# A change to a kernel

A Trainium2 kernel in Tile. Each change is traced through the code before it is run; then its result is given, and at the end why.

## The inputs

From the reference program:

~~~python
D_MODEL = 1024
BATCH = 1
SEQ = 2048
DEPTH = 1
GRID_W = 64
CTX_LEN = 256
ATT_HEADS = D_MODEL // 256
ATT_QK_DIM = 64
ATT_V_DIM = 2 * ATT_QK_DIM
ATT_WIDTH = ATT_HEADS * ATT_V_DIM
ATT_QK_WIDTH = ATT_HEADS * 2 * ATT_QK_DIM
LRU_WIDTH = D_MODEL - ATT_WIDTH
LRU_BLOCKS = 8
LRU_BLOCK_DIM = LRU_WIDTH // LRU_BLOCKS
LRU_C = 8.0
CONV_W = 4
CONV_LEFT = CONV_W // 2
IN_WIDTH = 2 * ATT_QK_WIDTH + ATT_WIDTH + 2 * LRU_WIDTH
FFN_HIDDEN = int(math.ceil(8 * D_MODEL / 3 / 256)) * 256
N_MOD = 6
Q_BLOCK = 128
ROPE_BASE = 10000.0
ROPE_FREQS = ATT_QK_DIM // 4
ATT_SCALE = ATT_QK_DIM ** -0.5
DEEPNORM_ALPHA = (2 * DEPTH) ** 0.25
DEEPNORM_BETA = (8 * DEPTH) ** -0.25
LN_EPS = 1e-6
RMS_EPS = 1e-5
kernel_name = 'hybrid_diffattn_rglru_block'
_first_inputs = setup_inputs
_narrow_inputs = setup_inputs
~~~

The reference program's inputs, by name, type and shape:

~~~text
x: float32 [1, 2048, 1024]
c: float32 [1, 1024]
ctx: float32 [1, 256, 1024]
c_ctx: float32 [1024]
w_ada: float32 [1, 1024, 6144]
b_ada: float32 [1, 6144]
w_in: float32 [1, 1024, 2560]
lam_q: float32 [1, 2, 64]
lam_k: float32 [1, 2, 64]
subln_g: float32 [1, 128]
conv_w: float32 [1, 4, 512]
conv_b: float32 [1, 512]
lru_w_gates: float32 [1, 2, 2, 8, 64, 64]
lru_b_gates: float32 [1, 2, 2, 8, 64]
lru_lambda: float32 [1, 2, 512]
w_out: float32 [1, 1024, 1024]
ln1_g: float32 [1, 1024]
ln1_b: float32 [1, 1024]
w_ffn_in: float32 [1, 1024, 5632]
w_ffn_out: float32 [1, 2816, 1024]
ln2_g: float32 [1, 1024]
ln2_b: float32 [1, 1024]
~~~

## The kernel

This version passes the check below. Parts that the changes do not touch are left out, as marked.

~~~python
import math
from contextlib import ExitStack
import numpy as np
import concourse.bass as bass
import concourse.tile as tile
from concourse import mybir
from concourse.masks import make_identity
from concourse._compat import with_exitstack
F32 = mybir.dt.float32
F32R = mybir.dt.float32r
AF = mybir.ActivationFunctionType
ALU = mybir.AluOpType
AX = mybir.AxisListType
PSUM = bass.MemoryType.PSUM
DRAM = bass.MemoryType.DRAM
P = 128
D = 1024
T = 2048
TC = 256
TA = T + TC
KD = D // P
NH = 4
NB = T // 512
NKT = TA // P
FH = 2816
NJ = FH // P
ALPHA = 2.0 ** 0.25
LN_EPS = 1e-6
RMS_EPS = 1e-5
# ... lines 30 to 32 left out
C_C = 0
# ... lines 34 to 39 left out
N_PRM = C_SUB + 1
@with_exitstack
def kernel_body(ctx: ExitStack, tc: tile.TileContext, x, cx, prm_d, w_ada, b_ada, w_in, lqk,
                      w_g, w_out, ln_d, w1, w2, cos_d, sin_d, out, dbg=None):
    nc = tc.nc
    V, S, G, PE = nc.vector, nc.scalar, nc.gpsimd, nc.tensor
    def as32(a):
        return a.bitcast(F32) if a.dtype == F32R else a
    def dma(o, i):
        nc.sync.dma_start(out=as32(o), in_=as32(i))
    dram = ctx.enter_context(tc.tile_pool(name="dram", bufs=1, space=DRAM))
    u_d = [dram.tile([P, TA], F32, tag=f"u{c}", name=f"u_d{c}") for c in range(4)]
    g_d = [dram.tile([P, T], F32, tag=f"g{c}", name=f"g_d{c}") for c in range(4)]
    hs_d = [dram.tile([P, T], F32, tag=f"hs{c}", name=f"hs_d{c}") for c in range(4)]
# ... lines 54 to 62 stand in the diff
    cp = ctx.enter_context(tc.tile_pool(name="cp", bufs=1))
    sm = ctx.enter_context(tc.tile_pool(name="sm", bufs=4))
    prm = cp.tile([P, N_PRM], F32, tag="prm", name="prm")
    dma(prm, prm_d)
    lqkb = cp.tile([P, 2, 2, 64], F32, tag="lqkb", name="lqkb")
    dma(lqkb, lqk.partition_broadcast(P))
    ident = cp.tile([P, P], F32, tag="ident", name="ident")
    make_identity(nc, ident)
    ones = cp.tile([P, 2], F32, tag="ones", name="ones")
# ... lines 72 to 81 stand in the diff
        t = sm.tile([P, n], F32, tag=f"{tag}t", name="rs_t")
        if wide:
            V.tensor_scalar(a, v, FMAX * 2.0 ** -64, 2.0 ** 64, ALU.min, ALU.mult)
            V.tensor_scalar(a, a, 1.0 / P, eps, ALU.mult, ALU.add)
            S.activation(y, a, AF.Sqrt, scale=2.0 ** -20)
            V.reciprocal(y, y)
            V.tensor_scalar(y, y, 2.0 ** -10, None, ALU.mult)
        else:
            V.tensor_scalar(a, v, eps, None, ALU.add)
            S.activation(y, a, AF.Sqrt)
            V.reciprocal(y, y)
        V.tensor_mul(t, a, y)
        V.tensor_mul(t, t, y)
        V.tensor_scalar(t, t, -0.5, 1.5, ALU.mult, ALU.add)
        V.tensor_mul(y, y, t)
        if wide:
            V.tensor_scalar(t, v, FMAX * 2.0 ** -64, None, ALU.is_le)
            V.tensor_mul(y, y, t)
        return y
    def ln_stats(src, mv, i):
        st = sm.tile([P, 2, 6], F32, tag="st", name="st")
        for g in range(2):
            V.bn_stats(st[:, g, :], src[:, g * 512:(g + 1) * 512])
        V.bn_aggr(mv[:, :, i], st)
    def mm3(ps, lh, ll, rh, rl, start, stop):
        PE.matmul(ps, lhsT=lh, rhs=rh, start=start, stop=False)
        PE.matmul(ps, lhsT=lh, rhs=rl, start=False, stop=False)
        PE.matmul(ps, lhsT=ll, rhs=rh, start=False, stop=stop)
    blocks = {"c": (T, TC), 0: (0, 512), 1: (512, 512), 2: (1024, 512), 3: (1536, 512)}
# ... lines 111 to 125 stand in the diff
                    dma(wa, w_ada[t * P:(t + 1) * P, 0:2 * D])
                    for n in range(4):
                        PE.matmul(pm[n][:2], lhsT=sc[:, t, :], rhs=wa[:, n * 512:(n + 1) * 512],
                                  start=(t == 0), stop=(t == KD - 1))
                mrow = ap_.tile([2, 2 * D], F32, tag="mrow", name="mrow", bufs=1)
                pt = psum("aux", "pmt")
                for n in range(4):
                    (V.tensor_copy if n % 2 else S.copy)(mrow[:, n * 512:(n + 1) * 512], pm[n][:2])
                    for i in range(4 * n, 4 * n + 4):
                        PE.transpose(pt[:, 2 * i:2 * i + 2], mrow[:, i * P:(i + 1) * P], ident[:2, :2])
# ... lines 136 to 181 stand in the diff
                ht = hts[b]
# ... lines 183 to 214 stand in the diff
                    xt = norm(order[n + 1])
# ... lines 216 to 232 stand in the diff
            e = cp.tile([P, 8], F32, tag="spe", name="spe")
            acc = cp.tile([P, 8], F32, tag="spacc", name="spacc")
            s_ = cp.tile([P, 8], F32, tag="sps", name="sps")
            V.tensor_scalar(nl, lam, -1.0, None, ALU.mult)
            V.tensor_tensor(e, lam, nl, ALU.max)
            S.activation(e, e, AF.Exp, scale=-1.0)
# ... lines 239 to 253 left out
            def lru(c):
                big = lambda nm: lp.tile([P, TA], F32, tag="big", name=nm, bufs=6)
                ub = lp.tile([P, T + TC + 5], F32, tag="big", name="ub", bufs=6)
# ... lines 257 to 261 left out
                gr = lp.tile([P, 4, P], F32, tag="ul", name="gr", bufs=1)
# ... lines 263 to 286 left out
                    uh = lp.tile([P, 512], F32R, tag="uh", name="uh", bufs=1)
                    ul = lp.tile([P, 512], F32R, tag="ul", name="ul", bufs=1)
# ... lines 289 to 296 left out
                HW = TA // 2
# ... lines 298 to 301 left out
                        ab = lp.tile([P, 2, HW], F32, tag="big", name="ab", bufs=6)
# ... lines 303 to 332 left out
            def lru_out(c):
                hs = lp.tile([P, T], F32, tag="big", name="hs", bufs=6)
                gg = lp.tile([P, T], F32, tag="big", name="gg", bufs=6)
                dma(hs, hs_d[c])
                dma(gg, g_d[c])
                S.activation(gg, gg, AF.Gelu_apprx_tanh)
                yield
                V.tensor_tensor(hs, hs, gg, ALU.mult)
                yield
                yh = lp.tile([P, T], F32R, tag="big", name="yh", bufs=6)
                yl = lp.tile([P, T], F32R, tag="big", name="yl", bufs=6)
# ... lines 344 to 379 stand in the diff
            bg = chain()
            state = {"hold": False, "g_done": False, "end": False}
            def pump(n):
                for _ in range(n):
                    if state["end"] or (state["hold"] and not state["g_done"]):
                        return
                    try:
                        if next(bg) == "drained":
                            state["hold"] = True
# ... lines 389 to 425 stand in the diff
                S.copy(hi, kf)
                G.tensor_tensor(lo, kf, hi.bitcast(F32), ALU.subtract)
                dst = k_d[c] if kind == "k" else q_d[c]
# ... lines 429 to 452 stand in the diff
    V.tensor_tensor(lamp, lqkb[:, 0], lqkb[:, 1], ALU.mult)
    V.tensor_reduce(lamb, lamp, AX.X, ALU.add)
    S.activation(lamb, lamb, AF.Exp)
    nlam = cp.tile([P, 1], F32, tag="nlam", name="nlam")
    sig = cp.tile([P, 1], F32, tag="sig", name="sig")
    V.tensor_tensor(nlam, lamb[:, 0:1], lamb[:, 1:2], ALU.subtract)
    V.tensor_scalar(nlam, nlam, LAM_INIT, -1.0, ALU.add, ALU.mult)
    V.tensor_scalar(nlam, nlam, 1.0e30, -1.0e30, ALU.min, ALU.max)
    V.tensor_scalar(sig, nlam, -1.0, None, ALU.mult)
    V.tensor_tensor(sig, sig, nlam, ALU.max)
# ... lines 463 to 470 stand in the diff
        def load_k(h, m):
            t = kp.tile([P, TA], F32R, tag="k", name="k", bufs=3)
            for part in range(2):
                dma(t[64 * part:64 * part + 64], k_d[h][part, 64 * m:64 * m + 64, :])
# ... lines 475 to 480 left out
        def load_q(h, b):
            t = kp.tile([P, 2, 2, 512], F32R, tag="q", name="q", bufs=2)
            for part in range(2):
                src = q_d[h][part, :, b * 512:(b + 1) * 512].rearrange("(m p) t -> p m t", p=64)
                for r in range(2):
                    dma(t[64 * r:64 * r + 64, :, part, :], src)
            qst[h, b] = t
        ath = {}
        def s_slots(h, b):
            if b == 0:
                load_k(h, 0)
# ... lines 492 to 498 stand in the diff
                es = []
                for m in range(2):
                    et = ep.tile([P, TA], F32, tag=f"e{m}", name=f"e{m}", bufs=3)
                    es.append(et)
                    for cc in range(3):
                        ps = psS.tile([P, 2, 512], F32, tag="s", name="ps_s")
                        for part in range(2):
                            for j in range(2):
                                c0 = (2 * cc + j) * 384
                                PE.matmul(ps[:, j, :384], lhsT=q[:, m, part, qt * P:(qt + 1) * P],
                                          rhs=kst[h, m][:, c0:c0 + 384], start=(part == 0), stop=(part == 1))
# ... lines 510 to 512 left out
                        if cc == 2:
                            V.tensor_reduce(nm[:, m:m + 1], mp[:, 3 * m:3 * m + 3], AX.X, ALU.min)
# ... lines 515 to 521 stand in the diff
                G.tensor_scalar(es[1], es[1], rr, 1.0, ALU.mult, ALU.mult)
                for g in range(3):
                    a = ep.tile([P, 768], F32, tag="a", name="a", bufs=16)
                    G.tensor_tensor(a, es[0][:, g * 768:(g + 1) * 768], es[1][:, g * 768:(g + 1) * 768], ALU.add)
                    ath[h, b, qt, g] = a
        def av_steps(h, b):
# ... lines 528 to 531 left out
            pend = None
            def av(j, ah, al):
                v = vst[h, j // 6]
                vh, vl = v[:, 0, j % 6], v[:, 1, j % 6]
# ... lines 536 to 538 left out
            for j in range(NKT):
# ... lines 540 to 549 left out
                pend = (j, ah, al)
                yield
            av(*pend)
            oh = ep.tile([P, 512], F32R, tag="oh", name="oh", bufs=2)
            ol = ep.tile([P, 512], F32R, tag="ol", name="ol", bufs=2)
            sq = ep.tile([P, 512], F32, tag="sq", name="sq", bufs=1)
# ... lines 556 to 568 stand in the diff
        avq = []
        def av_pump(n):
            while n > 0 and avq:
                try:
                    next(avq[0])
# ... lines 574 to 577 left out
        for n, (h, b) in enumerate(hb):
            if n + 1 < len(hb):
                load_q(*hb[n + 1])
            for s, _ in enumerate(s_slots(h, b)):
                if s == LAG and n > 0:
                    avq.append(av_steps(*hb[n - 1]))
                if avq:
                    credit += 19.0 / 24.0
                    while credit >= 1.0:
                        av_pump(1)
# ... lines 588 to 670 stand in the diff
            ln_stats(xt, mv, 0)
            rs = rsqrt(mv[:, 1], 1, LN_EPS, "l1")
# ... lines 673 to 684 stand in the diff
                ps = psX.tile([P, 512], F32, tag="x", name="ps_x")
                for i in range(4):
                    PE.transpose(ps[:, i * P:(i + 1) * P], xs[i][:, k * P:(k + 1) * P], ident)
                hf = tp.tile([P, 512], F32, tag="hf", name="hf4", bufs=2)
                S.activation(hf, ps, AF.Identity, bias=mod2[:, k:k + 1], scale=mod2[:, 8 + k:9 + k])
                hh = tp.tile([P, 512], F32R, tag="hh", name="hh", bufs=2)
                hl = tp.tile([P, 512], F32R, tag="hl", name="hl", bufs=2)
                S.copy(hh, hf)
# ... lines 693 to 826 stand in the diff
                src = t.bitcast(F32) if t.dtype == F32R else t
                dma(ap[i], src)
def _layout(i):
    f = lambda n: np.asarray(i[n])
    cc = np.stack([f("c")[0], f("c_ctx")]).reshape(2, KD, P).transpose(2, 1, 0).reshape(P, 16)
# ... lines 832 to 837 left out
    prm = np.concatenate([cc, bada, cw, cb, bg, lam, sub], axis=1)
    t = np.arange(T)
    row, col = (t // 64).astype(np.float32), (t % 64).astype(np.float32)
# ... lines 841 to 857 left out
def kernel(**inputs):
# ... lines 859 to 862 left out
    for name, a in _layout(inputs).items():
        a = np.ascontiguousarray(a)
        arrays[f"in_{name}"] = a
        args.append(nc.dram_tensor(f"in_{name}", a.shape, mybir.dt.from_np(a.dtype), kind="ExternalInput").ap())
# ... lines 867 to 871 left out
~~~

## The check

Each version is built for the chip and then run in the instruction-level simulator with its race detector on. The run must end, and the outputs must be finite and agree with the reference within bounds. A version can fail by a data race, a semaphore race, a deadlock, NaN or inf, wrong values, a read of memory that it has not written, or a refusal by the build. The simulator fills memory that was never written with NaN and refuses most reads of bytes that still belong to an earlier tile. Tile gives a tile its slot at its first write; tiles of one tag take their slots in the order in which the code first writes them, while other ready work may be reordered; a deadlock over slots is found when the kernel is built.

## Change 1, to the kernel above

~~~diff
--- before.py
+++ after.py
@@ -54,9 +54,8 @@
     k_d = [dram.tile([2, P, TA], F32R, tag=f"k{h}", name=f"k_d{h}") for h in range(NH)]
     q_d = [dram.tile([2, P, T], F32R, tag=f"q{h}", name=f"q_d{h}") for h in range(NH)]
     v_d = [dram.tile([2, P, NKT, P], F32R, tag=f"v{h}", name=f"v_d{h}") for h in range(NH)]
-    o_d = [dram.tile([2, P, T], F32R, tag=f"o{h}", name=f"o_d{h}") for h in range(NH)]
-    y_d = [dram.tile([2, P, T], F32R, tag=f"y{c}", name=f"y_d{c}") for c in range(4)]
-    ht_d = [dram.tile([P, 2, KD, 512], F32R, tag=f"ht{b}", name=f"ht_d{b}") for b in range(2)]
+    oy_d = [dram.tile([P, 2, 8, 512], F32R, tag=f"oy{b}", name=f"oy_d{b}") for b in range(NB)]
+    ht_d = [dram.tile([P, 2, KD, 512], F32R, tag=f"ht{b}", name=f"ht_d{b}") for b in range(3)]
     h2_d = [dram.tile([P, 2, KD, 512], F32R, tag=f"h2{b}", name=f"h2_d{b}") for b in range(NB)]
     x1_d = [dram.tile([P, D], F32, tag=f"x1{i}", name=f"x1_d{i}") for i in range(16)]
     mod_d = dram.tile([4, D], F32, tag="mod", name="mod_d")
@@ -72,10 +71,11 @@
     V.memset(ones, 1.0)
     neg1 = cp.tile([P, 1], F32, tag="neg1", name="neg1")
     V.memset(neg1, -1.0)
+    silc = cp.tile([P, KD], F32, tag="silc", name="silc")
     mod1 = cp.tile([P, 16, 2], F32, tag="mod1", name="mod1")
     mod2 = cp.tile([P, 16], F32, tag="mod2", name="mod2")
-    s0all = cp.tile([P, NH, 16], F32, tag="s0all", name="s0all")
-    ssall = cp.tile([P, NH, 16], F32, tag="ssall", name="ssall")
+    s0b = [cp.tile([P, NH, 4], F32, tag=f"s0b{b}", name=f"s0b{b}") for b in range(NB)]
+    ssb = [cp.tile([P, NH, 4], F32, tag=f"ssb{b}", name=f"ssb{b}") for b in range(NB)]
     def rsqrt(v, n, eps, tag, wide=False):
         a = sm.tile([P, n], F32, tag=f"{tag}a", name="rs_a")
         y = sm.tile([P, n], F32, tag=f"{tag}y", name="rs_y")
@@ -111,15 +111,30 @@
     with ExitStack() as s12:
         pp = s12.enter_context(tc.tile_pool(name="pp", bufs=4, space=PSUM))
         hp = s12.enter_context(tc.tile_pool(name="hp", bufs=2))
+        wp = s12.enter_context(tc.tile_pool(name="wp", bufs=4))
+        rp = s12.enter_context(tc.tile_pool(name="rp", bufs=2))
         def psum(tag, name):
             return pp.tile([P, 512], F32, tag=tag, name=name)
+        def new_ht():
+            return hp.tile([P, 2, KD, 512], F32R, tag="ht", name="ht")
+        def raw_w(c):
+            raw = wp.tile([P, KD, P], F32, tag="wraw", name="wraw", bufs=2)
+            dma(raw, w_in[c])
+            return raw
+        def prep_w(c):
+            raw = raw_w(c)
+            w = wp.tile([P, 2, KD, P], F32R, tag="w", name="w")
+            S.copy(w[:, 0], raw)
+            V.tensor_tensor(w[:, 1], raw, w[:, 0].bitcast(F32), ALU.subtract)
+            return w
         hts = {}
         with ExitStack() as s1:
-            xp = s1.enter_context(tc.tile_pool(name="xp", bufs=4))
+            xp = s1.enter_context(tc.tile_pool(name="xp", bufs=5))
             with ExitStack() as s0:
                 ap_ = s0.enter_context(tc.tile_pool(name="ada", bufs=3))
                 sc = ap_.tile([P, KD, 2], F32, tag="sc", name="sc", bufs=1)
                 S.activation(sc.rearrange("p a b -> p (a b)"), prm[:, C_C:C_C + 16], AF.Silu)
+                V.tensor_copy(silc, sc[:, :, 0])
                 pm = [psum("proj", f"pm{n}") for n in range(4)]
                 for t in range(KD):
                     wa = ap_.tile([P, 2 * D], F32, tag="wa", name="wa")
@@ -136,46 +151,60 @@
                 V.tensor_tensor(mod1, pt[:, :32].rearrange("p (a b) -> p a b", b=2),
                                 prm[:, C_BADA:C_BADA + 16].unsqueeze(2).to_broadcast([P, 16, 2]), ALU.add)
                 V.tensor_scalar(mod1[:, 8:16, :], mod1[:, 8:16, :], 1.0, None, ALU.add)
-            wp = s1.enter_context(tc.tile_pool(name="wp", bufs=1))
-            wu = wp.tile([P, 2, 4, KD, P], F32R, tag="wu", name="wu")
-            wv = wp.tile([P, 2, 4, KD, P], F32R, tag="wv", name="wv")
-            def load_w1(dst, i, c):
-                raw = xp.tile([P, KD, P], F32, tag="wraw", name="wraw", bufs=2)
-                dma(raw, w_in[c])
-                S.copy(dst[:, 0, i], raw)
-                G.tensor_tensor(dst[:, 1, i], raw, dst[:, 0, i].bitcast(F32), ALU.subtract)
+            vp = s1.enter_context(tc.tile_pool(name="vp", bufs=1))
+            wv = vp.tile([P, 2, 4, KD, P], F32R, tag="wv", name="wv")
+            def ada_rest():
+                for n in range(8):
+                    acc = vp.tile([P, 512], F32, tag="acc", name="adacc")
+                    for t2 in range(4):
+                        wa = vp.tile([P, 2, 512], F32, tag="wa", name="adaw", bufs=2)
+                        dma(wa, w_ada[t2 * 256:(t2 + 1) * 256, 2 * D + n * 512:2 * D + (n + 1) * 512]
+                            .rearrange("(t p) n -> p t n", p=P))
+                        for i in range(2):
+                            t = 2 * t2 + i
+                            if t == 0:
+                                V.tensor_scalar(acc, wa[:, 0], silc[:, 0:1], None, ALU.mult)
+                            else:
+                                V.scalar_tensor_tensor(acc, wa[:, i], silc[:, t:t + 1], acc, ALU.mult, ALU.add)
+                        yield
+                    ps = psum("aux", "ps_ada")
+                    PE.matmul(ps[:1], lhsT=ones[:, 0:1], rhs=acc, start=True, stop=True)
+                    row = vp.tile([1, 512], F32, tag="row", name="row")
+                    S.copy(row, ps[:1])
+                    dma(mod_d[n // 2:n // 2 + 1, (n % 2) * 512:(n % 2 + 1) * 512], row)
+                    yield
+            ada = ada_rest()
+            def ada_pump(n):
+                for _ in range(n):
+                    next(ada, None)
             def norm(b):
                 src = cx if b == "c" else x[blocks[b][0]:blocks[b][0] + 512]
                 n = blocks[b][1] // P
-                mv = xp.tile([P, 2, n], F32, tag="mv", name="mv", bufs=2)
+                mv = sm.tile([P, 2, 4], F32, tag="mv", name="mv", bufs=2)
                 xt = []
                 for i in range(n):
-                    t = xp.tile([P, D], F32, tag="x", name="x", bufs=5)
+                    t = xp.tile([P, D], F32, tag="x", name="x")
                     dma(t, src[i * P:(i + 1) * P])
                     ln_stats(t, mv, i)
                     xt.append(t)
-                rs = rsqrt(mv[:, 1], n, LN_EPS, "ln")
+                rs = rsqrt(mv[:, 1, :n], n, LN_EPS, "ln")
                 for i in range(n):
                     V.tensor_scalar(xt[i], xt[i], mv[:, 0, i:i + 1], rs[:, i:i + 1], ALU.subtract, ALU.mult)
                 return xt
             def lift(b, xt):
                 W = blocks[b][1]
                 w = 1 if b == "c" else 0
-                if b == "c":
-                    ht = hp.tile([P, 2, KD, TC], F32R, tag="htc", name="htc", bufs=1)
-                else:
-                    ht = hp.tile([P, 2, KD, 512], F32R, tag="ht", name="ht")
-                hts[b] = ht
+                ht = hts[b] = new_ht()
                 for k in range(KD):
                     ps = psum("aux", "ps_t")
                     for i, t in enumerate(xt):
                         PE.transpose(ps[:, i * P:(i + 1) * P], t[:, k * P:(k + 1) * P], ident)
-                    hf = xp.tile([P, W], F32, tag="hf", name="hf", bufs=2)
+                    hf = rp.tile([P, W], F32, tag="sh", name="hf")
                     S.activation(hf, ps[:, :W], AF.Identity, bias=mod1[:, k, w:w + 1],
                                  scale=mod1[:, 8 + k, w:w + 1])
-                    V.tensor_copy(ht[:, 0, k, :], hf)
-                    V.tensor_tensor(ht[:, 1, k, :], hf, ht[:, 0, k, :].bitcast(F32), ALU.subtract)
-                if b in (0, 1):
+                    V.tensor_copy(ht[:, 0, k, :W], hf)
+                    V.tensor_tensor(ht[:, 1, k, :W], hf, ht[:, 0, k, :W].bitcast(F32), ALU.subtract)
+                if b in (0, 1, 2):
                     dma(ht_d[b], ht)
             def proj_u(b):
                 t0, W = blocks[b]
@@ -183,32 +212,33 @@
                 for c in range(4):
                     ps = psum("proj", "ps_u")
                     for k in range(KD):
-                        mm3(ps[:, :W], wu[:, 0, c, k], wu[:, 1, c, k], ht[:, 0, k], ht[:, 1, k], k == 0, k == KD - 1)
-                    uo = xp.tile([P, W], F32, tag="uo", name="uo", bufs=2)
+                        mm3(ps[:, :W], wu[c][:, 0, k], wu[c][:, 1, k], ht[:, 0, k, :W], ht[:, 1, k, :W],
+                            k == 0, k == KD - 1)
+                    uo = rp.tile([P, W], F32, tag="kf", name="uo")
                     S.copy(uo, ps[:, :W])
                     dma(u_d[c][:, t0:t0 + W], uo)
+                    ada_pump(1)
             def proj_v(b):
                 t0, W = blocks[b]
                 ht = hts[b]
-                for i2 in range(W // 256):
-                    vh = xp.tile([P, 2, 512], F32R, tag="vh", name="vh", bufs=2)
-                    vl = xp.tile([P, 2, 512], F32R, tag="vl", name="vl", bufs=2)
-                    for i in range(2):
-                        ps = psum("proj", "ps_v")
-                        sl = slice((2 * i2 + i) * P, (2 * i2 + i + 1) * P)
-                        for k in range(KD):
-                            mm3(ps, ht[:, 0, k, sl], ht[:, 1, k, sl], wv[:, 0, :, k], wv[:, 1, :, k],
-                                k == 0, k == KD - 1)
-                        S.copy(vh[:, i], ps)
-                        V.tensor_tensor(vl[:, i], ps, vh[:, i].bitcast(F32), ALU.subtract)
-                    kt = t0 // P + 2 * i2
+                for i in range(W // P):
+                    vh = rp.tile([P, 512], F32R, tag="hi", name="vh")
+                    vl = rp.tile([P, 512], F32R, tag="lo", name="vl")
+                    ps = psum("proj", "ps_v")
+                    sl = slice(i * P, (i + 1) * P)
+                    for k in range(KD):
+                        mm3(ps, ht[:, 0, k, sl], ht[:, 1, k, sl], wv[:, 0, :, k], wv[:, 1, :, k],
+                            k == 0, k == KD - 1)
+                    S.copy(vh, ps)
+                    V.tensor_tensor(vl, ps, vh.bitcast(F32), ALU.subtract)
+                    kt = t0 // P + i
                     for h in range(NH):
-                        dma(v_d[h][0, :, kt:kt + 2, :], vh[:, :, h * P:(h + 1) * P])
-                        dma(v_d[h][1, :, kt:kt + 2, :], vl[:, :, h * P:(h + 1) * P])
-            order = [0, 1, "c", 2, 3]
+                        dma(v_d[h][0, :, kt, :], vh[:, h * P:(h + 1) * P])
+                        dma(v_d[h][1, :, kt, :], vl[:, h * P:(h + 1) * P])
+                    ada_pump(2)
+            order = [0, 1, 2, "c", 3]
             xt = norm(order[0])
-            for i in range(4):
-                load_w1(wu, i, 12 + i)
+            wu = [prep_w(12 + c) for c in range(4)]
             lift(order[0], xt)
             for n, b in enumerate(order):
                 if n + 1 < len(order):
@@ -216,17 +246,15 @@
                 proj_u(b)
                 if n == 0:
                     for i in range(4):
-                        load_w1(wv, i, 8 + i)
-                if n + 1 < len(order) and n != 2 and n != 1:
+                        raw = raw_w(8 + i)
+                        S.copy(wv[:, 0, i], raw)
+                        V.tensor_tensor(wv[:, 1, i], raw, wv[:, 0, i].bitcast(F32), ALU.subtract)
                     lift(order[n + 1], xt)
-                    proj_v(b)
-                else:
-                    proj_v(b)
-                    if n + 1 < len(order):
-                        lift(order[n + 1], xt)
+                proj_v(b)
+                if 0 < n and n + 1 < len(order):
+                    lift(order[n + 1], xt)
+            ada_pump(100)
         with ExitStack() as s2:
-            wp = s2.enter_context(tc.tile_pool(name="w2p", bufs=3))
-            rp = s2.enter_context(tc.tile_pool(name="rp", bufs=2))
             lp = s2.enter_context(tc.tile_pool(name="lp", bufs=1))
             lam = prm[:, C_LAM:C_LAM + 8]
             nl = cp.tile([P, 8], F32, tag="nl", name="nl")
@@ -344,36 +372,13 @@
                 S.copy(yh, hs)
                 yield
                 G.tensor_tensor(yl, hs, yh.bitcast(F32), ALU.subtract)
-                dma(y_d[c][0], yh)
-                yield
-                dma(y_d[c][1], yl)
-            def ada_rest():
-                sc = lp.tile([P, KD], F32, tag="sc2", name="sc2")
-                S.activation(sc, prm[:, C_C:C_C + 16:2], AF.Silu)
-                for n in range(8):
-                    acc = lp.tile([P, 512], F32, tag="uh", name="adacc", bufs=1)
-                    for t2 in range(2):
-                        wa = lp.tile([P, 4, 512], F32, tag="big", name="adaw", bufs=6)
-                        dma(wa, w_ada[t2 * 512:(t2 + 1) * 512, 2 * D + n * 512:2 * D + (n + 1) * 512]
-                            .rearrange("(t p) n -> p t n", p=P))
-                        for t in range(4):
-                            if t2 + t == 0:
-                                V.tensor_scalar(acc, wa[:, 0], sc[:, 0:1], None, ALU.mult)
-                            else:
-                                V.scalar_tensor_tensor(acc, wa[:, t], sc[:, 4 * t2 + t:4 * t2 + t + 1], acc,
-                                                       ALU.mult, ALU.add)
-                            if t % 2:
-                                yield
-                    ps = psum("aux", "ps_ada")
-                    PE.matmul(ps[:1], lhsT=ones[:, 0:1], rhs=acc, start=True, stop=True)
-                    row = lp.tile([1, 512], F32, tag="ul", name="row", bufs=1)
-                    S.copy(row, ps[:1])
-                    dma(mod_d[n // 2:n // 2 + 1, (n % 2) * 512:(n % 2 + 1) * 512], row)
+                for part, t in ((0, yh), (1, yl)):
+                    for b in range(NB):
+                        dma(oy_d[b][:, part, 4 + c, :], t[:, b * 512:(b + 1) * 512])
                     yield
             def chain():
                 for c in range(4):
                     yield from lru(c)
-                yield from ada_rest()
                 yield "drained"
                 for c in range(4):
                     yield from lru_out(c)
@@ -389,37 +394,31 @@
                     except StopIteration:
                         state["end"] = True
             tabs = {}
-            def load_tabs(half):
-                ct = rp.tile([P, 1024], F32, tag="ct", name="ct", bufs=1)
-                st = rp.tile([P, 1024], F32, tag="st_", name="st_", bufs=1)
-                dma(ct, cos_d[:, half * 1024:(half + 1) * 1024])
-                dma(st, sin_d[:, half * 1024:(half + 1) * 1024])
-                tabs["c"], tabs["s"] = ct, st
-            def prep_w(c):
-                raw = wp.tile([P, KD, P], F32, tag="wraw", name="wraw", bufs=1)
-                dma(raw, w_in[c])
-                wh = wp.tile([P, KD, P], F32R, tag="wh", name="wh")
-                wl = wp.tile([P, KD, P], F32R, tag="wl", name="wl")
-                S.copy(wh, raw)
-                G.tensor_tensor(wl, raw, wh.bitcast(F32), ALU.subtract)
-                return wh, wl
+            def load_tabs(b):
+                ct = rp.tile([P, 512], F32, tag="ct", name="ct")
+                st = rp.tile([P, 512], F32, tag="st_", name="st_")
+                dma(ct, cos_d[:, b * 512:(b + 1) * 512])
+                dma(st, sin_d[:, b * 512:(b + 1) * 512])
+                tabs[b] = ct, st
+            def load_ht(b):
+                hts[b] = new_ht()
+                dma(hts[b], ht_d[b])
             def proj(kind, c, b, w):
                 t0, W = blocks[b]
                 ht = hts[b]
                 ps = psum("proj", "ps_p")
                 for k in range(KD):
-                    mm3(ps[:, :W], w[0][:, k], w[1][:, k], ht[:, 0, k], ht[:, 1, k], k == 0, k == KD - 1)
+                    mm3(ps[:, :W], w[:, 0, k], w[:, 1, k], ht[:, 0, k, :W], ht[:, 1, k, :W], k == 0, k == KD - 1)
                 kf = rp.tile([P, W], F32, tag="kf", name="kf", bufs=2)
                 S.copy(kf, ps[:, :W])
                 if kind == "g":
                     dma(g_d[c][:, t0:t0 + W], kf)
                     return
                 if b != "c":
-                    r0 = t0 % 1024
                     sh = rp.tile([P, W], F32, tag="sh", name="sh", bufs=2)
                     V.stream_shuffle(sh, kf, SWAP)
-                    G.tensor_tensor(kf, kf, tabs["c"][:, r0:r0 + W], ALU.mult)
-                    V.tensor_tensor(sh, sh, tabs["s"][:, r0:r0 + W], ALU.mult)
+                    G.tensor_tensor(kf, kf, tabs[b][0], ALU.mult)
+                    V.tensor_tensor(sh, sh, tabs[b][1], ALU.mult)
                     V.tensor_tensor(kf, kf, sh, ALU.add)
                 hi = rp.tile([P, W], F32R, tag="hi", name="hi", bufs=2)
                 lo = rp.tile([P, W], F32R, tag="lo", name="lo", bufs=2)
@@ -429,24 +428,26 @@
                 dma(dst[0, :, t0:t0 + W], hi)
                 dma(dst[1, :, t0:t0 + W], lo)
             base = {"q": 0, "k": 4, "g": 16}
-            sweeps = [(k, c, [2, 3] + (["c"] if k == "k" else [])) for k in "kgq" for c in range(4)]
-            sweeps += [(k, c, [0, 1]) for k in "gkq" for c in range(4)]
-            load_tabs(1)
-            ws = [prep_w(base[sweeps[0][0]] + sweeps[0][1])]
-            for n, (kind, c, bl) in enumerate(sweeps):
-                if n + 1 < len(sweeps):
-                    ws.append(prep_w(base[sweeps[n + 1][0]] + sweeps[n + 1][1]))
-                if n == 12:
-                    for b in (0, 1):
-                        hts[b] = hp.tile([P, 2, KD, 512], F32R, tag="ht", name="ht")
-                        dma(hts[b], ht_d[b])
-                    load_tabs(0)
-                if n == 16:
+            plan = [("k", ["c", 3], [3], None), ("g", [3, 2], [], 2), ("q", [3, 2], [2], None),
+                    ("k", [2, 0], [0], 0), ("g", [0, 1], [], 1), ("q", [0, 1], [1], None), ("k", [1], [], None)]
+            chunks = [(kind, c) for kind, *_ in plan for c in range(4)]
+            ws = [prep_w(base[chunks[0][0]] + chunks[0][1])]
+            n = 0
+            for kind, bl, tb, hb_ in plan:
+                if hb_ is not None:
+                    load_ht(hb_)
+                for b in tb:
+                    load_tabs(b)
+                for c in range(4):
+                    n += 1
+                    if n < len(chunks):
+                        ws.append(prep_w(base[chunks[n][0]] + chunks[n][1]))
+                    w = ws.pop(0)
+                    for b in bl:
+                        proj(kind, c, b, w)
+                        pump(7)
+                if kind == "g" and 0 in bl:
                     state["g_done"] = True
-                w = ws.pop(0)
-                for b in bl:
-                    proj(kind, c, b, w)
-                    pump(8)
             pump(10 ** 6)
     lamb = cp.tile([P, 2], F32, tag="lamb", name="lamb")
     lamp = cp.tile([P, 2, 64], F32, tag="lamp", name="lamp")
@@ -463,8 +464,8 @@
     V.tensor_scalar(sig, sig, 1.0, None, ALU.max)
     V.reciprocal(sig, sig)
     with ExitStack() as s3:
+        ep = s3.enter_context(tc.tile_pool(name="ep", bufs=2))
         kp = s3.enter_context(tc.tile_pool(name="kp", bufs=1))
-        ep = s3.enter_context(tc.tile_pool(name="ep", bufs=2))
         psS = s3.enter_context(tc.tile_pool(name="psS", bufs=2, space=PSUM))
         psT = s3.enter_context(tc.tile_pool(name="psT", bufs=2, space=PSUM))
         kst, vst, qst = {}, {}, {}
@@ -492,7 +493,6 @@
                 load_k(h, 1)
             q = qst[h, b]
             for qt in range(4):
-                ti = 4 * b + qt
                 mp = sm.tile([P, 6], F32, tag="mp", name="mp")
                 nm = sm.tile([P, 2], F32, tag="nm", name="nm")
                 ss = sm.tile([P, 2], F32, tag="ss", name="ss")
@@ -515,7 +515,7 @@
                             S.activation(et, et, AF.Exp, bias=nm[:, m:m + 1], scale=-1.0,
                                          accum_out=ss[:, m:m + 1])
                         yield
-                V.tensor_copy(s0all[:, h, ti:ti + 1], ss[:, 0:1])
+                V.tensor_copy(s0b[b][:, h, qt:qt + 1], ss[:, 0:1])
                 rr = sm.tile([P, 1], F32, tag="rr", name="rr")
                 V.reciprocal(rr, ss[:, 1:2])
                 V.scalar_tensor_tensor(rr, rr, nlam, ss[:, 0:1], ALU.mult, ALU.mult)
@@ -556,13 +556,13 @@
             S.copy(oh, po)
             S.activation(sq, po, AF.Square, scale=sig)
             V.tensor_tensor(ol, po, oh.bitcast(F32), ALU.subtract)
-            dma(o_d[h][0, :, b * 512:(b + 1) * 512], oh)
-            dma(o_d[h][1, :, b * 512:(b + 1) * 512], ol)
+            dma(oy_d[b][:, 0, h, :], oh)
+            dma(oy_d[b][:, 1, h, :], ol)
             yield
             pss = psT.tile([P, 512], F32, tag="pt", name="pss", bufs=3)
             for qt in range(4):
                 PE.matmul(pss[:, qt:qt + 1], lhsT=sq[:, qt * P:(qt + 1) * P], rhs=ones[:, 0:1], start=True, stop=True)
-            V.tensor_copy(ssall[:, h, 4 * b:4 * b + 4], pss[:, :4])
+            V.tensor_copy(ssb[b][:, h, :], pss[:, :4])
         hb = [(h, b) for h in range(NH) for b in range(NB)]
         load_q(*hb[0])
         LAG = 6
@@ -588,83 +588,77 @@
                         credit -= 1.0
         avq.append(av_steps(*hb[-1]))
         av_pump(10 ** 6)
+    fe = ctx.enter_context(tc.tile_pool(name="fe", bufs=1, side="right"))
     with ExitStack() as s4:
         wp = s4.enter_context(tc.tile_pool(name="w4", bufs=1))
-        op = s4.enter_context(tc.tile_pool(name="op", bufs=2))
         tp = s4.enter_context(tc.tile_pool(name="tp", bufs=2))
         psW = s4.enter_context(tc.tile_pool(name="psW", bufs=3, space=PSUM))
         psX = s4.enter_context(tc.tile_pool(name="psX", bufs=2, space=PSUM))
-        bm = tp.tile([P, D], F32, tag="x", name="bm", bufs=4)
-        g1b = tp.tile([P, D], F32, tag="x", name="g1b", bufs=4)
+        xtile = lambda nm: tp.tile([P, D], F32, tag="x", name=nm, bufs=4)
+        bm, g1b = xtile("bm"), xtile("g1b")
         dma(g1b, mod_d[0:1, :].partition_broadcast(P))
         dma(bm, b_ada[2 * D:3 * D].partition_broadcast(P))
         dma(mod2, mod_d[1:3, :].rearrange("a (t p) -> p (a t)", p=P))
-        lg = wp.tile([P, D], F32, tag="lg", name="lg")
-        lb = wp.tile([P, D], F32, tag="lb", name="lb")
-        dma(lg, ln_d[0].partition_broadcast(P))
-        dma(lb, ln_d[1].partition_broadcast(P))
         V.tensor_tensor(g1b, g1b, bm, ALU.add)
         V.tensor_tensor(mod2, mod2, prm[:, C_BADA + 24:C_BADA + 40], ALU.add)
         V.tensor_scalar(mod2[:, 8:16], mod2[:, 8:16], 1.0, None, ALU.add)
         gs = cp.tile([P, 1], F32, tag="gs", name="gs")
         V.tensor_scalar(gs, prm[:, C_SUB:C_SUB + 1], 1.0 - LAM_INIT, None, ALU.mult)
-        f = cp.tile([P, NH * 16], F32, tag="hf_", name="hf_")
-        i0 = cp.tile([P, NH * 16], F32, tag="hi0", name="hi0")
-        ssf = ssall.rearrange("p a b -> p (a b)")
-        V.reciprocal(i0, s0all.rearrange("p a b -> p (a b)"))
         rsig = cp.tile([P, 1], F32, tag="rsig", name="rsig")
         V.reciprocal(rsig, sig)
-        V.tensor_scalar(f, i0, rsig, 2.0 ** -32, ALU.mult, ALU.mult)
-        V.tensor_scalar(f, f, 2.0 ** 63, None, ALU.min)
-        V.tensor_tensor(ssf, ssf, f, ALU.mult)
-        V.scalar_tensor_tensor(ssf, ssf, 2.0 ** 63, f, ALU.min, ALU.mult)
-        rh = rsqrt(ssf, NH * 16, RMS_EPS, "hd", wide=True)
-        rhs_ = cp.tile([P, NH * 16], F32, tag="rhs_", name="rhs_")
-        V.tensor_tensor(rhs_, rh, i0, ALU.mult)
-        woh = wp.tile([P, KD, D], F32R, tag="woh", name="woh")
-        wol = wp.tile([P, KD, D], F32R, tag="wol", name="wol")
+        wo = []
         for k in range(KD):
-            raw = tp.tile([P, D], F32, tag="x", name="woraw", bufs=4)
+            raw = xtile("woraw")
             dma(raw, w_out[k * P:(k + 1) * P, :])
             if k < 4:
                 V.scalar_tensor_tensor(raw, raw, gs, g1b, ALU.mult, ALU.mult)
             else:
                 V.tensor_tensor(raw, raw, g1b, ALU.mult)
-            S.copy(woh[:, k], raw)
-            (V if k % 2 else G).tensor_tensor(wol[:, k], raw, woh[:, k].bitcast(F32), ALU.subtract)
-        ob, yb = {}, {}
-        def load_oy(b):
-            o = op.tile([P, 2, NH, 512], F32R, tag="o", name="o")
-            y = op.tile([P, 2, 4, 512], F32R, tag="y", name="y")
+            w = wp.tile([P, 2, D], F32R, tag=f"wo{k}", name=f"wo{k}")
+            S.copy(w[:, 0], raw)
+            (V if k % 2 else G).tensor_tensor(w[:, 1], raw, w[:, 0].bitcast(F32), ALU.subtract)
+            wo.append(w)
+        lg = wp.tile([P, D], F32, tag="lg", name="lg")
+        lb = wp.tile([P, D], F32, tag="lb", name="lb")
+        dma(lg, ln_d[0].partition_broadcast(P))
+        dma(lb, ln_d[1].partition_broadcast(P))
+        def head_norm(b):
+            n = NH * 4
+            f = sm.tile([P, n], F32, tag="hn_f", name="hn_f")
+            i0 = sm.tile([P, n], F32, tag="hn_i", name="hn_i")
+            ssf = ssb[b].rearrange("p a b -> p (a b)")
+            V.reciprocal(i0, s0b[b].rearrange("p a b -> p (a b)"))
+            V.tensor_scalar(f, i0, rsig, 2.0 ** -32, ALU.mult, ALU.mult)
+            V.tensor_scalar(f, f, 2.0 ** 63, None, ALU.min)
+            V.tensor_tensor(ssf, ssf, f, ALU.mult)
+            V.scalar_tensor_tensor(ssf, ssf, 2.0 ** 63, f, ALU.min, ALU.mult)
+            rh = rsqrt(ssf, n, RMS_EPS, "hd", wide=True)
+            V.tensor_tensor(rh, rh, i0, ALU.mult)
+            return rh
+        def out_tile(b, i, rh, xs):
+            ti = 4 * b + i
+            oy = tp.tile([P, 2, 8, P], F32R, tag="oy", name="oy", bufs=2)
             for part in range(2):
-                for h in range(4):
-                    dma(o[:, part, h], o_d[h][part, :, b * 512:(b + 1) * 512])
-                    dma(y[:, part, h], y_d[h][part, :, b * 512:(b + 1) * 512])
-            ob[b], yb[b] = o, y
-        def out_tile(b, i, xs):
-            ti = 4 * b + i
-            sl = slice(i * P, (i + 1) * P)
-            xt = tp.tile([P, D], F32, tag="x", name="x4", bufs=4)
+                dma(oy[:, part], oy_d[b][:, part, :, i * P:(i + 1) * P])
+            xt = xtile("x4")
             dma(xt, x[ti * P:(ti + 1) * P, :])
             xv = xt.rearrange("p (a b) -> p a b", a=2)
-            G.tensor_scalar(xt, xt, ALPHA, 1.0, ALU.mult, ALU.mult)
+            S.mul(xt, xt, ALPHA)
             for g in range(5):
                 ps = psW.tile([P, 2, 512], F32, tag="w", name="ps_w")
-                src = ob[b] if g < 4 else yb[b]
-                ks = [g] if g < 4 else range(4)
+                ks = [g] if g < 4 else range(4, 8)
                 for kk in ks:
-                    kw = kk if g < 4 else kk + 4
-                    lh, ll = src[:, 0, kk, sl], src[:, 1, kk, sl]
+                    lh, ll = oy[:, 0, kk], oy[:, 1, kk]
                     st, en = kk == ks[0], kk == ks[-1]
                     for hf in range(2):
                         c = slice(hf * 512, (hf + 1) * 512)
-                        PE.matmul(ps[:, hf], lhsT=lh, rhs=woh[:, kw, c], start=st, stop=False)
-                        PE.matmul(ps[:, hf], lhsT=lh, rhs=wol[:, kw, c], start=False, stop=False)
+                        PE.matmul(ps[:, hf], lhsT=lh, rhs=wo[kk][:, 0, c], start=st, stop=False)
+                        PE.matmul(ps[:, hf], lhsT=lh, rhs=wo[kk][:, 1, c], start=False, stop=False)
                     for hf in range(2):
                         c = slice(hf * 512, (hf + 1) * 512)
-                        PE.matmul(ps[:, hf], lhsT=ll, rhs=woh[:, kw, c], start=False, stop=en)
+                        PE.matmul(ps[:, hf], lhsT=ll, rhs=wo[kk][:, 0, c], start=False, stop=en)
                 if g < 4:
-                    V.scalar_tensor_tensor(xv, ps, rhs_[:, 16 * g + ti:16 * g + ti + 1], xv, ALU.mult, ALU.add)
+                    V.scalar_tensor_tensor(xv, ps, rh[:, 4 * g + i:4 * g + i + 1], xv, ALU.mult, ALU.add)
                 else:
                     V.tensor_tensor(xv, ps, xv, ALU.add)
             mv = sm.tile([P, 2, 1], F32, tag="mv4", name="mv4")
@@ -673,12 +667,13 @@
             V.tensor_scalar(xt, xt, mv[:, 0], rs, ALU.subtract, ALU.mult)
             G.tensor_tensor(xt, xt, lg, ALU.mult)
             G.tensor_tensor(xt, xt, lb, ALU.add)
-            dma(x1_d[ti], xt)
             mw = sm.tile([P, 2, 1], F32, tag="mw4", name="mw4")
             ln_stats(xt, mw, 0)
             rs = rsqrt(mw[:, 1], 1, LN_EPS, "l2")
             xh = tp.tile([P, D], F32, tag="xh", name="xh", bufs=5)
             V.tensor_scalar(xh, xt, mw[:, 0], rs, ALU.subtract, ALU.mult)
+            S.mul(xt, xt, ALPHA)
+            dma(x1_d[ti], xt)
             xs.append(xh)
         def lift2(b, xs):
             for k in range(KD):
@@ -693,134 +688,128 @@
                 G.tensor_tensor(hl, hf, hh.bitcast(F32), ALU.subtract)
                 dma(h2_d[b][:, 0, k], hh)
                 dma(h2_d[b][:, 1, k], hl)
-        load_oy(0)
         prev = None
         for b in range(NB):
-            if b + 1 < NB:
-                load_oy(b + 1)
+            rh = head_norm(b)
             xs = []
             for i in range(4):
-                out_tile(b, i, xs)
+                out_tile(b, i, rh, xs)
                 if i == 0 and prev is not None:
                     lift2(b - 1, prev)
             prev = xs
         lift2(NB - 1, prev)
     with ExitStack() as s5:
-        hp = s5.enter_context(tc.tile_pool(name="hp5", bufs=2))
-        wp = s5.enter_context(tc.tile_pool(name="wp5", bufs=2))
-        tp = s5.enter_context(tc.tile_pool(name="tp5", bufs=2))
-        cp5 = s5.enter_context(tc.tile_pool(name="cp5", bufs=1))
+        hp = s5.enter_context(tc.tile_pool(name="hp5", bufs=1))
+        tp = s5.enter_context(tc.tile_pool(name="tp5", bufs=3))
         psA = s5.enter_context(tc.tile_pool(name="psA", bufs=2, space=PSUM))
         psB = s5.enter_context(tc.tile_pool(name="psB", bufs=4, space=PSUM))
-        g2b = cp5.tile([P, D], F32, tag="g2b", name="g2b")
-        lg = cp5.tile([P, D], F32, tag="lg5", name="lg5")
-        lb = cp5.tile([P, D], F32, tag="lb5", name="lb5")
+        h2, w1t, accs = {}, {}, {}
+        def load_h2(tb, s):
+            t = (hp if s else fe).tile([P, 2, KD, 512], F32R, tag="h2", name="h2")
+            dma(t, h2_d[2 * tb + s])
+            h2[tb, s] = t
+        def prep_w1(j):
+            for ab in range(2):
+                raw = fe.tile([P, KD, P], F32, tag="w1r", name="w1r")
+                dma(raw, w1[j, ab])
+                w = fe.tile([P, 2, KD, P], F32R, tag="w1", name="w1_", bufs=3)
+                S.copy(w[:, 0], raw)
+                V.tensor_tensor(w[:, 1], raw, w[:, 0].bitcast(F32), ALU.subtract)
+                w1t[ab] = w
+        load_h2(0, 0)
+        prep_w1(0)
+        load_h2(0, 1)
+        g2b = hp.tile([P, D], F32, tag="g2b", name="g2b")
+        lg = hp.tile([P, D], F32, tag="lg5", name="lg5")
+        lb = hp.tile([P, D], F32, tag="lb5", name="lb5")
         dma(g2b, mod_d[3:4, :].partition_broadcast(P))
         dma(lb, b_ada[5 * D:6 * D].partition_broadcast(P))
         V.tensor_tensor(g2b, g2b, lb, ALU.add)
         dma(lg, ln_d[2].partition_broadcast(P))
         dma(lb, ln_d[3].partition_broadcast(P))
-        h2, w1t, w2t, accs = {}, {}, {}, {}
-        def load_h2(tb, s):
-            t = hp.tile([P, 2, KD, 512], F32R, tag="h2", name="h2")
-            dma(t, h2_d[2 * tb + s])
-            h2[tb, s] = t
-        def prep_w1(j):
-            for ab in range(2):
-                raw = wp.tile([P, KD, P], F32, tag="w1r", name="w1r", bufs=2)
-                dma(raw, w1[j, ab])
-                wh = wp.tile([P, KD, P], F32R, tag="w1h", name="w1h", bufs=3)
-                wl = wp.tile([P, KD, P], F32R, tag="w1l", name="w1l", bufs=3)
-                S.copy(wh, raw)
-                V.tensor_tensor(wl, raw, wh.bitcast(F32), ALU.subtract)
-                w1t[ab] = (wh, wl)
         def prep_w2(j):
-            raw = wp.tile([P, D], F32, tag="w2r", name="w2r", bufs=1)
+            raw = tp.tile([P, D], F32, tag="w2r", name="w2r", bufs=1)
             dma(raw, w2[j * P:(j + 1) * P, :])
-            wh = wp.tile([P, D], F32R, tag="w2h", name="w2h")
-            wl = wp.tile([P, D], F32R, tag="w2l", name="w2l")
-            S.copy(wh, raw)
-            V.tensor_tensor(wl, raw, wh.bitcast(F32), ALU.subtract)
-            return wh, wl
+            G.tensor_tensor(raw, raw, g2b, ALU.mult)
+            w = tp.tile([P, 2, D], F32R, tag="w2", name="w2_")
+            S.copy(w[:, 0], raw)
+            V.tensor_tensor(w[:, 1], raw, w[:, 0].bitcast(F32), ALU.subtract)
+            return w
         def mm1(tb, s, wts, hid):
             h = h2[tb, s]
             pab = []
             for ab in range(2):
                 ps = psA.tile([P, 512], F32, tag=f"ab{ab}", name=f"ps_{ab}")
-                wh, wl = wts[ab]
+                w = wts[ab]
                 for k in range(KD):
-                    mm3(ps, wh[:, k], wl[:, k], h[:, 0, k], h[:, 1, k], k == 0, k == KD - 1)
+                    mm3(ps, w[:, 0, k], w[:, 1, k], h[:, 0, k], h[:, 1, k], k == 0, k == KD - 1)
                 pab.append(ps)
                 yield
-            sa = tp.tile([P, 512], F32, tag="sa", name="sa")
+            sa = tp.tile([P, 512], F32, tag="sa", name="sa", bufs=2)
             S.activation(sa, pab[0], AF.Silu)
             V.tensor_tensor(sa, sa, pab[1], ALU.mult)
             sl = slice(s * 512, (s + 1) * 512)
-            S.copy(hid[0][:, sl], sa)
-            V.tensor_tensor(hid[1][:, sl], sa, hid[0][:, sl].bitcast(F32), ALU.subtract)
-        def mm2_units(tb, j, hid, w):
+            S.copy(hid[:, 0, sl], sa)
+            V.tensor_tensor(hid[:, 1, sl], sa, hid[:, 0, sl].bitcast(F32), ALU.subtract)
+        def load_acc(tb):
             for i in range(8):
-                if j == 0:
-                    accs[tb, i] = tp.tile([P, D], F32, tag="acc", name="acc", bufs=8)
+                accs[tb, i] = tp.tile([P, D], F32, tag="acc", name="acc", bufs=8)
+                dma(accs[tb, i], x1_d[8 * tb + i])
+        def mm2_units(tb, hw, last):
+            for i in range(8):
                 acc = accs[tb, i]
                 sl = slice(i * P, (i + 1) * P)
                 for hf in range(2):
                     c = slice(hf * 512, (hf + 1) * 512)
                     ps = psB.tile([P, 512], F32, tag="f", name="ps_f")
-                    PE.matmul(ps, lhsT=hid[0][:, sl], rhs=w[0][:, c], start=True, stop=False)
-                    PE.matmul(ps, lhsT=hid[0][:, sl], rhs=w[1][:, c], start=False, stop=False)
-                    PE.matmul(ps, lhsT=hid[1][:, sl], rhs=w[0][:, c], start=False, stop=True)
-                    if j == 0:
-                        S.copy(acc[:, c], ps)
-                    else:
-                        V.tensor_tensor(acc[:, c], ps, acc[:, c], ALU.add)
+                    for n, (hid, w) in enumerate(hw):
+                        PE.matmul(ps, lhsT=hid[:, 0, sl], rhs=w[:, 0, c], start=(n == 0), stop=False)
+                        PE.matmul(ps, lhsT=hid[:, 0, sl], rhs=w[:, 1, c], start=False, stop=False)
+                        PE.matmul(ps, lhsT=hid[:, 1, sl], rhs=w[:, 0, c], start=False, stop=(n == len(hw) - 1))
+                    V.tensor_tensor(acc[:, c], ps, acc[:, c], ALU.add)
                     yield
-                if j == NJ - 1:
+                if last:
                     finish(tb, i)
         def finish(tb, i):
-            ti = 8 * tb + i
             acc = accs[tb, i]
-            xt = tp.tile([P, D], F32, tag="x1", name="x1", bufs=2)
-            dma(xt, x1_d[ti])
-            V.tensor_tensor(acc, acc, g2b, ALU.mult)
-            V.scalar_tensor_tensor(acc, xt, ALPHA, acc, ALU.mult, ALU.add)
             mv = sm.tile([P, 2, 1], F32, tag="mv5", name="mv5")
             ln_stats(acc, mv, 0)
             rs = rsqrt(mv[:, 1], 1, LN_EPS, "l5")
-            V.tensor_scalar(xt, acc, mv[:, 0], rs, ALU.subtract, ALU.mult)
-            G.tensor_tensor(xt, xt, lg, ALU.mult)
-            G.tensor_tensor(xt, xt, lb, ALU.add)
-            dma(out[ti * P:(ti + 1) * P, :], xt)
-        load_h2(0, 0)
-        load_h2(0, 1)
-        prep_w1(0)
+            V.tensor_scalar(acc, acc, mv[:, 0], rs, ALU.subtract, ALU.mult)
+            e = V if (tb, i) == (1, 7) else G
+            e.tensor_tensor(acc, acc, lg, ALU.mult)
+            e.tensor_tensor(acc, acc, lb, ALU.add)
+            dma(out[(8 * tb + i) * P:(8 * tb + i + 1) * P, :], acc)
         pend = None
         for tb in range(2):
+            held = []
             for j in range(NJ):
                 wts = dict(w1t)
-                w2s = prep_w2(j)
-                hid = [tp.tile([P, 1024], F32R, tag=f"hid{p_}", name=f"hid{p_}") for p_ in range(2)]
-                first = True
+                hid = tp.tile([P, 2, 1024], F32R, tag="hid", name="hid")
                 for s in range(2):
-                    for _ in mm1(tb, s, wts, hid):
+                    for n, _ in enumerate(mm1(tb, s, wts, hid)):
                         if pend is not None:
                             for _ in range(4):
                                 next(pend, None)
-                    if first:
-                        first = False
-                if pend is not None:
-                    for _ in pend:
-                        pass
+                for _ in pend or ():
+                    pass
+                if j == 0:
+                    load_acc(tb)
+                w2s = prep_w2(j)
                 if j == NJ - 1 and tb == 0:
                     for s in range(2):
                         load_h2(1, s)
                 if not (j == NJ - 1 and tb == 1):
                     prep_w1((j + 1) % NJ)
-                pend = mm2_units(tb, j, hid, w2s)
+                held.append((hid, w2s))
+                pend = None
+                if j < NJ - 3 or j == NJ - 1:
+                    pend = mm2_units(tb, held, j == NJ - 1)
+                    held = []
         for _ in pend:
             pass
     if dbg:
-        scr = {"u": u_d, "g": g_d, "hs": hs_d, "k": k_d, "q": q_d, "v": v_d, "o": o_d, "y": y_d,
+        scr = {"u": u_d, "g": g_d, "hs": hs_d, "k": k_d, "q": q_d, "v": v_d, "oy": oy_d,
                "h2": h2_d, "x1": x1_d, "mod": [mod_d], "ht": ht_d}
         for name, ap in dbg.items():
             for i, t in enumerate(scr[name]):
~~~

### Trace

**Step 1, the hunks in order.**
- DRAM: `o_d` and `y_d` become `oy_d[b]` [P,2,8,512]; `ht_d` grows to 3.
- Constants: `silc` added; `s0all`/`ssall` become `s0b[b]`/`ssb[b]` [P,NH,4].
- s12: `wp` (w×4, wraw×2) and `rp` now span both phases; `new_ht`, `raw_w`, `prep_w` added.
- s1: `vp` holds `wv`, acc, wa×2, row; `ada_rest` moves here; mv goes to `sm`; the context block uses a 512-wide ht; order is `[0, 1, 2, "c", 3]`.
- s2: `lru_out` writes `oy_d`; per-block tables; `plan` replaces the sweeps.
- s3: ep/kp opening order swapped; statistics go per block.
- s4: `fe` on the right side, `wo` as 8 tiles, `head_norm(b)`, oy loaded per tile, x1 stored already scaled by ALPHA.
- s5: w2 pre-multiplied by g2b, acc loaded from x1, `held` groups of three, hid×3, w2×3.

**Step 2, ht slots in s1.** Two slots. lift(0) takes A and lift(1) takes B. At n=1, lift(2) follows proj_v(1), and A was last read by proj_v(0). lift("c") takes B after block 1 is done; lift(3) takes A after block 2. So "c" and 3 survive, as plan entry 0 needs. Does anything read columns 256..511 of the context tile, never written? proj_u uses `ht[:, 0, k, :W]`, proj_v runs `range(W // P)` = 2, proj uses `:W`. The full-tile store is limited to `if b in (0, 1, 2)`. No stale read.

**Step 3, the plan.** k ["c",3]; load 2 into B after "c" is finished; g [3,2]; q [3,2]; load 0 into A, where 3 was last used by q; k [2,0]; load 1 into B after k has read 2; g [0,1]; q [0,1]; k [1]. Coverage: k has c,3,2,0,1; g and q each have all four. Tables have two slots: 3,2, then 0 replaces 3 (last used in q [3,2]), then 1 replaces 2 (last used in k [2,0]). Each `tabs[b]` is present when used. `ht_d[2]` is written by lift(2).

**Step 4, weight slots.** wu holds four w tiles through s1. The first s2 prep needs wu[0]'s slot, released by proj_u(3), traced earlier. Later at most two are live. The wv raws use the same two wraw slots and are consumed at once.

**Step 5, ada_rest.** `silc` is copied from `sc[:, :, 0]` before the ada pool closes. `_layout` stacks c first and transposes to [P,KD,2], so index 0 is c, matching the old stride of 2. t = 2*t2+i covers 0..7; only t=0 initialises acc. The rows of `w_ada` are t2*256 onwards, split (t p). There are 8·5 = 40 yields; the `ada_pump` calls inside s1 finish them before vp closes. Rows fill mod_d[n//2], halves n%2, all 4×1024. The matmul writes one bank of tag aux, and ACT reads it. PSUM: proj 4 + aux 4 = 8 banks.

**Step 6, norm.** mv is [P,2,4]; for "c" only two columns are written, and `mv[:, 1, :n]` reads only those. Closed.

**Step 7, drain order.** `g_done` is set after plan entry ("g", [0,1]), when all g blocks are emitted for every c. lru_out reads g_d only past "drained", and `pump` returns under hold until then. The final pump(10**6) ends the chain. lru's body is left out; its printed tiles use lp alone.

**Step 8, oy_d.** Head h goes to slot h, y block c to 4+c; columns are within block b. out_tile reads `[:, part, :, i*P:(i+1)*P]`, shape [P,8,P], into `oy[:, part]`. kk 4..7 now indexes wo directly, equal to the old kk+4. All slots are written: h by av_steps, 4+c by the part/b loops.

**Step 9, head_norm.** ssb[b] flattened is 4h+qt; the scalar is `rh[:, 4 * g + i]`. n=16. The y tile has 4 buffers in sm with one head_norm per b, so rh stays live. All s0b and ssb columns are written in s3. Left-out lines 510-512 might name the removed `ti`; the printed lines do not.

**Step 10, ALPHA and g2b.** xh is computed from unscaled xt, then `S.mul(xt, xt, ALPHA)` and the store. load_acc brings ALPHA·x1; `mm2_units` adds hid·(w2·g2b). finish then normalises. This equals the former sum. GpSimd multiplies only SBUF raws. g2b's bias add is traced before prep_w2, and lb is reloaded before finish.

**Step 11, held groups.** NJ=22. j=0..18 each make a one-item pend. j=19: pend 18 drains, held=[19], pend None. j=20: held=[19,20]. j=21: all three, last=True. hid has 3 slots: hid21 needs hid18's, drained in j=19. At tb=1, j=0 the new hid is first written after 8 of 16 units, while hid19 still has readers later in the code. Is that a slot cycle? The `S.copy(hid[:, 0, sl], sa)` must wait for those 8 units. They need hid19-21, w2 19-21, psB and acc, none of which comes from the new hid. PE can do mm1 s=1 as well: ab0/ab1 have two banks each, and s=0 uses one of each. No edge returns to hid, so it resolves. The next w2 and load_acc(1) come after the drain of pend, and acc slots free after each out DMA.

**Step 12, w1 and h2.** w1 has 3 slots, 2 per j; prep for j+1 follows both mm1. h2 has one slot in fe and one in hp; load_h2(1,s) follows the last mm1 of tb 0.

**Step 13, accumulation.** Each ps group has start at n==0 and stop on the last, one bank, without another group interleaved in it. psA 4 + psB 4 = 8; psW 6 + psX 2 = 8.

**Step 14, space in KiB.** s1: hp 64, wp 40, rp at most 24, xp 20, vp 44 = 192. s4: fe 60 (32+4+24), w4 72, tp 16+12+16+20 = 64, total 196. s5: fe 60, hp 44, tp 88 = 192. s2: 128 plus lp about 62. The passing s1 held hp 80, wp 64, xp 52 = 196 beside a cp/sm whose hd tiles and f/i0/rhs_ were larger. Thus 196 fits under the same 208. s3 keeps its tile sizes.

**Step 15, operand legality.** `S.mul` on SBUF is an ordinary multiply by a constant. VectorE takes one PSUM input each time. Full-partition operands start in quadrant 0. x tiles in s4 keep the bm, g1b, raw order with 4 slots.

**Step 16, weighing.** No fault is established. The riskiest new access is the first write of hid at tb=1, j=0 against the three-item pend; it closes because `mm2_units` takes only the held pairs. Remaining doubt lies in how the scheduler handles that wait and in the left-out lines. The forecast is a pass.

Verdict before the run: it passes the check (chance of passing: 83 in 100).

### Result

The version passed the check.

## Why change 1 passed

A near version produced NaN or inf:

~~~text
output 0 (1, 2048, 1024): relative error nan (under 2e-2 is asked for); farthest at (0, 896, 0): nan for -1.7767773866653442; 131072 of 2097152 elements are not finite
~~~

From that version to this one:

~~~diff
--- before.py
+++ after.py
@@ -792,4 +792,6 @@
                             for _ in range(4):
                                 next(pend, None)
+                for _ in pend or ():
+                    pass
                 if j == 0:
                     load_acc(tb)
~~~

The easiest place to break was the end of a token half. `mm2_units` yields 16 times (8 tiles × 2 halves), and `if last: finish(tb, i)` stands after the second yield of each tile. So `finish(tb, 7)` needs a 17th resumption. The loop over `mm1` resumes `pend` 2 × 2 × 4 = 16 times, which stops at the last yield. `for _ in pend or (): pass` gives the 17th, and `finish(0, 7)` issues the normalisation and the store to `out`.

The near version lacks exactly those two lines. At tb=1, j=0, `pend` is then replaced with `finish(0, 7)` never traced. Tile 7 of tb=0 covers rows 896 to 1023: 128 × 1024 = 131072 elements, the count in the message, whose farthest element is in row 896. Those output bytes stay unwritten and read as NaN. Other dropped generators had `last` false, so nothing remained in them, and `for _ in pend:` after both loops finishes tb=1. The rule comes from the code (generator resumption) plus the checker's stated NaN fill. On a chip the rows would also lack their result (not run).

The trace in hindsight. The forecast was right. Step 11 came closest: it counted "8 of 16 units" before the new hid write and relied on "the drain of pend", but never counted that all 16 resumptions are spent on yields and `finish(0, 7)` needs one more. Step 16 ranked the hid write as riskiest, whereas the near version shows the drain line carries the result. The pass settles the doubt over the hid wait and the space totals for the build. Step 9 left `ti` in unprinted lines open and step 7 leaned on the unprinted body of `lru`; step 11 guessed at where the scheduler puts the Sqrt.

To carry over. When a change interleaves a generator by a fixed number of `next` calls, count its yields and look for work after the last one: that tail needs one further resumption or an explicit drain before the generator is replaced.
